# A change to a kernel

A Trainium2 kernel in Tile. Each change is traced through the code before it is run; then its result is given, and at the end why.

## The inputs

From the reference program:

~~~python
D_MODEL = 1024
BATCH = 1
SEQ = 512
DEPTH = 2
GRID_W = 64
CTX_LEN = 256
HEAD_DIM = 64
N_HEADS = D_MODEL // HEAD_DIM
HEADS_A = N_HEADS // 2
HEADS_B = N_HEADS - HEADS_A
GQA_GROUP = 4
KV_A = HEADS_A // GQA_GROUP
KV_B = HEADS_B // GQA_GROUP
WINDOW = 128
Q_BLOCK = 128
HEADS_C = D_MODEL // (2 * HEAD_DIM)
FFN_HIDDEN = ((8 * D_MODEL // 3 + 255) // 256) * 256
ROPE_THETA = 10000.0
EPS = 1e-6
NEG_INF = -1e30
N_EVEN = (DEPTH + 1) // 2
N_ODD = DEPTH // 2
EVEN_IN = (HEADS_A + 2 * KV_A + HEADS_B + 2 * KV_B) * HEAD_DIM
EVEN_OUT = (HEADS_A + HEADS_B) * HEAD_DIM
ODD_IN = 3 * 2 * HEADS_C * HEAD_DIM
ODD_OUT = HEADS_C * 2 * HEAD_DIM
kernel_name = "hybrid_dit_window_axial_diff_prefix"
_drawn_inputs = setup_inputs
def setup_inputs(seed: int = 0) -> dict:
    key = jax.random.key(seed)
    ks = jax.random.split(key, 26)
    f32 = jnp.float32
    def nrm(k, shape, s):
        return jax.random.normal(k, shape, f32) * s
    def gain(k, shape):
        return 1.0 + 0.02 * jax.random.normal(k, shape, f32)
    D, F, d = D_MODEL, FFN_HIDDEN, HEAD_DIM
    return {
        "x": nrm(ks[0], (BATCH, SEQ, D), 1.0),
        "c": nrm(ks[1], (BATCH, D), 1.0),
        "ctx": nrm(ks[2], (BATCH, CTX_LEN, D), 1.0),
        "c_ctx": nrm(ks[3], (D,), 1.0),
        "mod_w": nrm(ks[4], (DEPTH, D, 6 * D), 0.5 * D ** -0.5),
        "mod_b": nrm(ks[5], (DEPTH, 6 * D), 0.02),
        "norm_mix_w": gain(ks[6], (DEPTH, D)),
        "norm_ffn_w": gain(ks[7], (DEPTH, D)),
        "ev_w_in": nrm(ks[8], (N_EVEN, D, EVEN_IN), D ** -0.5),
        "ev_w_out": nrm(ks[9], (N_EVEN, EVEN_OUT, D), EVEN_OUT ** -0.5),
        "ev_qn_a": gain(ks[10], (N_EVEN, d)),
        "ev_kn_a": gain(ks[11], (N_EVEN, d)),
        "ev_qn_b": gain(ks[12], (N_EVEN, d)),
        "ev_kn_b": gain(ks[13], (N_EVEN, d)),
        "ev_sink_a": nrm(ks[14], (N_EVEN, HEADS_A), 0.5),
        "od_w_in": nrm(ks[15], (N_ODD, D, ODD_IN), D ** -0.5),
        "od_w_out": nrm(ks[16], (N_ODD, ODD_OUT, D), ODD_OUT ** -0.5),
        "od_qn": gain(ks[17], (N_ODD, d)),
        "od_kn": gain(ks[18], (N_ODD, d)),
        "od_lq1": nrm(ks[19], (N_ODD, d), 0.1),
        "od_lk1": nrm(ks[20], (N_ODD, d), 0.1),
        "od_lq2": nrm(ks[21], (N_ODD, d), 0.1),
        "od_lk2": nrm(ks[22], (N_ODD, d), 0.1),
        "od_subln": gain(ks[23], (N_ODD, 2 * d)),
        "ffn_w_in": nrm(ks[24], (DEPTH, D, 2 * F), D ** -0.5),
        "ffn_w_out": nrm(ks[25], (DEPTH, F, D), F ** -0.5),
    }
def setup_inputs(seed=0):
    import zlib
    import numpy as np
    out = dict(_drawn_inputs(seed))
    spreads = {}
    factors = {'norm_mix_w': 8.0,
     'norm_ffn_w': 6.625,
     'ev_qn_a': 8.0,
     'ev_kn_a': 8.0,
     'ev_qn_b': 8.0,
     'ev_kn_b': 8.0,
     'ev_sink_a': 8.0,
     'od_qn': 8.0,
     'od_kn': 8.0,
     'od_lq1': 8.0,
     'od_lk1': 8.0,
     'od_lq2': 37.516,
     'od_lk2': 8.0,
     'od_subln': 197.35}
    for name, (base, spread) in spreads.items():
        noise = np.random.default_rng([zlib.crc32(name.encode()), seed]).standard_normal(out[name].shape)
        drawn = base * np.exp(spread * noise) if base else spread * noise
        out[name] = __import__('jax').numpy.asarray(drawn.astype(out[name].dtype))
    for name, factor in factors.items():
        out[name] = (out[name] * factor).astype(out[name].dtype)
    return out
~~~

## The kernel

This version passes the check below. Parts that the changes do not touch are left out, as marked.

~~~python
import math
from contextlib import ExitStack, contextmanager
from itertools import islice
import numpy as np
import concourse.bass as bass
import concourse.tile as tile
from concourse import mybir
from concourse._compat import with_exitstack
F32 = mybir.dt.float32
F32R = mybir.dt.float32r
BF16 = mybir.dt.bfloat16
AF = mybir.ActivationFunctionType
# ... lines 13 to 47 left out
def backbone(es: ExitStack, tc: tile.TileContext, x, c, ctx, c_ctx, mod_w, mod_b, norm_mix_w, norm_ffn_w,
# ... lines 49 to 54 left out
    keep = es.enter_context(tc.tile_pool(name="keep", bufs=1))
# ... lines 56 to 69 left out
        return keep.tile(shape, F32, name=name, tag="raw", bufs=2)
    def acc_tile(name, n=512, one=None):
        if one is None:
# ... lines 73 to 76 left out
    def tr_tile(name, shape, dt=F32, one=None):
        if one is None:
# ... lines 79 to 130 left out
    def mod_steps(l, part, n, new_tile, pool, bank, wide=None, room=("modr", 1)):
        width, pieces = 256, 2
        c0 = part * D + n * width
        ps = p_1.tile([P, width], F32, name="mod", tag=bank) if wide is None else \
# ... lines 135 to 157 left out
    def mod_stream(groups, pool, bank):
# ... lines 159 to 161 left out
        def bank_tile(name, shape):
            one = bank()
            return tr_tile(name, shape) if one is None else p_1.tile(shape, F32, name=name, tag=one)
# ... lines 165 to 214 left out
                for _ in rows.pop():
                    pass
            if full:
                rows.append(sums(full.pop()))
                next(rows[0])
            if len(raws) == 2 or not pieces and raws:
                with behind("evac"):
                    products(*raws.pop(0))
            if pieces:
                load(*pieces.pop(0))
            yield
    def add_mod(l, part, k0, k1, ps, streams):
        mc = modc[l][:, part, k0:k1, 0:streams]
        nc.vector.tensor_tensor(mc, ps, bc(bcol[:, l, part, k0:k1], 2, streams), ALU.add)
        if part in (1, 4):
            f = 0 if part == 1 else 1
            w0 = 16 + 16 * f + 8 * l
            nc.vector.scalar_tensor_tensor(aff[l][:, f, k0:k1, 0:streams], mc, 1.0,
                                           bc(cols[:, w0 + k0:w0 + k1], 2, streams), ALU.add, ALU.mult)
    gmem = {}
    def gate_mem(l, part, i, bank=None):
        ps = tr_tile("gps", [KT, P]) if bank is None else p_1.tile([KT, P], F32, name="gps", tag=bank)
        nc.tensor.transpose(ps, modc[l][:, part, :, i], ident)
        row = small.tile([KT, P], F32, name="grow", tag="grow", bufs=2)
        nc.vector.tensor_copy(row, ps)
        mem = gmem[l, part, i] = dram.tile([KT, P], F32, name="gmem", tag=f"gmem{l}{part}{i}")
        nc.sync.dma_start(mem, row)
    def gate_row(l, part, i, pool):
        if (l, part, i) not in gmem:
            gate_mem(l, part, i)
        g = pool.tile([P, D], F32, name=f"g{i}", tag=f"g{i}")
        with tc.issue_after(turn["load"].ins):
            nc.sync.dma_start(g, dram_rows(gmem[l, part, i].rearrange("k p -> (k p)")))
        return g
    hT = [[keep.tile([P, KT, SEQ], F32R, name=f"hT{j}", tag=f"hT{j}"), None] for j in range(2)]
    def ctx_room(shape, dtype, name):
        return [keep.tile(shape, dtype, name=f"{name}{j}", tag=f"hTc{j}") for j in range(2)]
    def open_ctx():
        for j, new in enumerate(ctx_room([P, KT, TOK - SEQ], F32R, "hTc")):
            hT[j][1] = new
    open_ctx()
    def cols_T(j, s0, s1):
        return hT[j][0][:, :, s0:s1] if s1 <= SEQ else hT[j][1][:, :, s0 - SEQ:s1 - SEQ]
    def tile_T(j, t):
        return cols_T(j, t * P, (t + 1) * P)
    def norm_steps(t, xt, l, f, pool, tags=(("nh", 2), ("nhc", 2)), room=None, bank=tr_tile, to=None, pool_scale=False):
        i = 0 if t < NTX else 1
        h, hc = room or (pool.tile([P, KT, P], F32, name=name, tag=tag, bufs=n)
                         for name, (tag, n) in zip(("nh", "nhc"), tags))
        halves = hc if isinstance(hc, list) else [hc[:, 0:4], hc[:, 4:8]]
        ss = small.tile([P, 1], F32, name="nss", tag="nss")
        xt = xt.rearrange("p (k c) -> p k c", c=P)
        turn["square"] = nc.scalar.activation(h, xt, AF.Square, accum_out=ss)
        r = rsqrt(ss, 1, 1.0 / D, "n")
        if pool_scale:
            turn["pool_scale"] = nc.gpsimd.tensor_scalar(h, xt, r, 1.0, ALU.mult, ALU.mult)
        else:
            turn[f"scaled{t}"] = nc.scalar.activation(h, xt, AF.Copy, scale=r)
        yield
        for g in range(2):
            pt = bank("npt", [P, 4, P])
            for k in range(4):
                turn["npt"] = nc.tensor.transpose(pt[:, k, :], h[:, 4 * g + k, :], ident)
            ks = slice(4 * g, 4 * g + 4)
            for k in range(4):
                kk = 4 * g + k
                sc, sh = aff[l][:, f, kk, i:i + 1], modc[l][:, 3 * f, kk, i:i + 1]
                if g:
                    nc.scalar.activation(halves[g][:, k], pt[:, k, :], AF.Identity, bias=sh, scale=sc)
                else:
                    nc.vector.tensor_scalar(halves[g][:, k], pt[:, k, :], sc, sh, ALU.mult, ALU.add)
            hi, lo = (to(j, g) if to else tile_T(j, t)[:, ks] for j in range(2))
            turn["hi"] = nc.scalar.copy(hi, halves[g])
            (nc.gpsimd if g and not pool_scale else nc.vector).tensor_sub(lo, halves[g], f32(hi))
    def norm_hT(*args, **kw):
        with tc.high_priority(300):
            for _ in norm_steps(*args, **kw):
                pass
    def unit(pool, views, shape, bufs, name, sub=None, new_tile=raw_tile):
        raw = new_tile(shape, name + "r")
# ... lines 295 to 300 stand in the diff
            nc.scalar.copy(hi, raw)
            (sub or nc.vector).tensor_sub(lo, raw, f32(hi))
        return hi, lo
    def load_x(t, back=False):
        xt = keep.tile([P, D], F32, name=f"x{t}", tag="xo", bufs=6)
        src, t0 = (out if back else x, t) if t < NTX else (ctx, t - NTX)
        nc.sync.dma_start(xt, src[0, t0 * P:(t0 + 1) * P, :])
        return xt
    def rope_tables(pool, wq, wk):
        rp = raw_tile([P, NTX, 2, HD], "rp")
        nc.sync.dma_start(rp, rope)
        w = pool.tile([P, 2, HD], F32, name="rw", tag="rw")
        nc.sync.dma_start(w[:, 0, :], dram_rows(wq))
        nc.sync.dma_start(w[:, 1, :], dram_rows(wk))
        nc.vector.tensor_scalar(w[:, 0, :], w[:, 0, :], HD ** -0.5, None, ALU.mult)
        tb = pool.tile([P, 2, NTX, 2, HD], F32, name="rt", tag="rt")
        for j in range(2):
            nc.vector.tensor_tensor(tb[:, j, :, 0, :], rp[:, :, 0, :], bc(w[:, j, :], 1, NTX), ALU.mult)
            sw = swap_pairs(w[:, j, :])
            nc.vector.tensor_tensor(tb[:, j, :, 1, :].rearrange("p t (a b) -> p t a b", b=2),
                                    rp[:, :, 1, :].rearrange("p t (a b) -> p t a b", b=2),
                                    bc(sw, 1, NTX), ALU.mult)
        return w, tb
    def head_tables(pool, wq, wk, nq, nk):
        rp = raw_tile([P, NTX, 2, HD], "rp")
        nc.sync.dma_start(rp, rope)
        n = nq + nk
        w = pool.tile([P, 2, 2, HD], F32, name="rw", tag="rw")
        nc.sync.dma_start(w[:, 0, 0, :], dram_rows(wq))
        nc.sync.dma_start(w[:, 0, 1, :], dram_rows(wk))
        nc.vector.tensor_scalar(w[:, 0, 0, :], w[:, 0, 0, :], HD ** -0.5, None, ALU.mult)
        for j in range(2):
            nc.vector.tensor_copy(w[:, 1, j, :].rearrange("p (a b) -> p a b", b=2), swap_pairs(w[:, 0, j, :]))
        tb = pool.tile([P, NTX, 2, n, HD], F32, name="rt", tag="rt")
        wc = pool.tile([P, n, HD], F32, name="rc", tag="rc")
        for j, h0, m in ((0, 0, nq), (1, nq, nk)):
            nc.vector.tensor_copy(wc[:, h0:h0 + m], bc(w[:, 0, j, :], 1, m))
            for i in range(2):
                wj = bc(bc(w[:, i, j, :], 1, m), 1, NTX)
                nc.vector.tensor_tensor(tb[:, :, i, h0:h0 + m], bc(rp[:, :, i, :], 2, m), wj, ALU.mult)
        return wc, tb
    def rotate_all(raw, h0, n, t, wc, tb, pool):
        sq = pool.tile([P, n * HD], F32, name="sq", tag="qz", bufs=2)
        nc.scalar.activation(sq, raw, AF.Square)
        ss = small.tile([P, n], F32, name="qss", tag="qss")
        nc.vector.tensor_reduce(ss, sq.rearrange("p (h d) -> p h d", d=HD), AX.X, ALU.add)
        r = rsqrt(ss, n, 1.0 / HD, "q")
        y = pool.tile([P, n, HD], F32, name="qy", tag="qy", bufs=2)
        rh = raw.rearrange("p (h d) -> p h d", d=HD)
        if t >= NTX:
            nc.vector.tensor_tensor(y, rh, wc[:, h0:h0 + n], ALU.mult)
            return y, r
        z = pool.tile([P, n, HD], F32, name="qz", tag="qz", bufs=2)
        nc.vector.tensor_tensor(z.rearrange("p h (a b) -> p (h a) b", b=2),
                                swap_pairs(raw), tb[:, t, 1].rearrange("p h (a b) -> p (h a) b", b=2), ALU.mult)
        nc.vector.tensor_tensor(y, rh, tb[:, t, 0], ALU.mult)
        nc.vector.tensor_add(y, y, z)
        return y, r
    def rotate(raw, nq, nk, t, w, tb, pool):
        n = nq + nk
        sq = pool.tile([P, n * HD], F32, name="sq", tag="qz", bufs=2)
        nc.scalar.activation(sq, raw, AF.Square)
        ss = small.tile([P, n], F32, name="qss", tag="qss")
        nc.vector.tensor_reduce(ss, sq.rearrange("p (h d) -> p h d", d=HD), AX.X, ALU.add)
        r = rsqrt(ss, n, 1.0 / HD, "q")
        y = pool.tile([P, n, HD], F32, name="qy", tag="qy", bufs=2)
        rh = raw.rearrange("p (h d) -> p h d", d=HD)
        parts = [p for p in ((0, 0, nq), (1, nq, nk)) if p[2]]
        if t >= NTX:
            for j, h0, m in parts:
                nc.vector.tensor_tensor(y[:, h0:h0 + m], rh[:, h0:h0 + m], bc(w[:, j, :], 1, m), ALU.mult)
            return y, r
        z = pool.tile([P, n, HD], F32, name="qz", tag="qz", bufs=2)
        for j, h0, m in parts:
            sn = tb[:, j, t, 1, :].rearrange("p (a b) -> p a b", b=2)
            nc.vector.tensor_tensor(z[:, h0:h0 + m].rearrange("p h (a b) -> p h a b", b=2),
                                    swap_pairs(rh[:, h0:h0 + m]), bc(sn, 1, m), ALU.mult)
            nc.vector.tensor_tensor(y[:, h0:h0 + m], rh[:, h0:h0 + m], bc(tb[:, j, t, 0, :], 1, m), ALU.mult)
        nc.vector.tensor_add(y, y, z)
        return y, r
# ... lines 381 to 386 left out
    def residual(xt, ps, g, n, pool=None, eng=nc.vector, rb=2):
        tmp = ps if pool is None else pool.tile([P, 512], F32, name="rtmp", tag="rtmp", bufs=rb)
# ... lines 389 to 556 left out
    def weight1(h, u, wh, sub, new_tile=raw_tile):
        def views(raw):
            for j in range(3):
                yield raw[:, :, j * P:(j + 1) * P], od_w_in[
                    0, u * 256:(u + 1) * 256, j * D + h * P:j * D + (h + 1) * P].rearrange("(j p) n -> p j n", p=P)
        return unit(wh, views, [P, 2, 384], WBUF, "wi", sub, new_tile)
# ... lines 563 to 652 left out
    def out_unit(raw, hi, lo, sub, pieces=1):
# ... lines 654 to 662 left out
        for k, raw in enumerate(raws):
            nc.sync.dma_start(raw, ev_w_out[0, k * P:(k + 1) * P, :])
        for raw in raws:
# ... lines 666 to 669 left out
    class OutProj:
# ... lines 671 to 675 left out
        def operand(self, t, parts=((0, 4), (4, 8)), bank=tr_tile):
            ohi, olo = tile_T(0, t), tile_T(1, t)
            if self.l == 0:
                if self.xs[t] is None:
# ... lines 680 to 717 left out
        for th, after in (("1", (last_norm, differences)), ("2", (None, last_difference))):
# ... lines 719 to 729 left out
    def gate_up_blocks(l, N, H, order, first_raw, next_raw, ring, ahead, early, tmp, deep, hid, singles, z, after, done=None):
        raw, sums, ops, psum, tmps = {}, {}, {}, {}, {}
# ... lines 732 to 783 left out
        def bank(f, i):
            if (f, i) not in psum:
                b = i if isinstance(i, int) else i[0]
# ... lines 787 to 862 left out
        held = 2
        g = [gate_row(0, 5, i, pool) for i in range(2)]
        for p, tiles in enumerate(((4, 5, 0), (1, 2, 3))):
# ... lines 866 to 908 left out
        held = 4
# ... lines 910 to 1052 left out
    at = Pool("mix0")
    sink = at.pool.tile([P, 8], F32, name="sink")
    nc.sync.dma_start(sink, dram_rows(ev_sink_a[0]))
    negsink = at.pool.tile([P, 8], F32, name="negsink")
# ... lines 1057 to 1082 left out
    def scores0(i):
        if i not in attend:
            b, t = steps[i]
            attend[i] = attend0(b, t, state, o_t, sink, negsink, at.pool)
# ... lines 1087 to 1095 left out
    def mod_run(n):
        for _ in range(n):
            if mods:
                mod_runs.append(mod_steps(*mods.pop(0), raw_tile, at.pool, "acc0"))
# ... lines 1100 to 1110 left out
    if True:
# ... lines 1112 to 1213 left out
        at.close()
# ... lines 1215 to 1293 left out
    groups.append([(1, 2, n, 1) for n in range(4)])
    streams = {}
    def mod_hook():
        if not streams:
            streams[0] = mod_stream(groups, mods0[0].pool, lambda: "acc1")
        if next(streams[0], True):
            if gates:
                gate_mem(*gates.pop(0), "acc1")
    gates = [(0, 5, 0), (0, 5, 1), (1, 2, 0)]
    def next_raw0(name):
        return ring.pool.tile([P, 4, P], F32, name="wr", tag="wr", bufs=6)
    if True:
        early = [[z[0][:, 4 * a:4 * a + 4, half:] for z in hT] for a in range(2)]
        gate_up_blocks(0, half, H, block_order(last_norm, differences, last_difference, mod_hook), raw_quarters(),
                       next_raw0, ring.pool, 6, early, tmp.pool, 1, hid_stage, singles, one_z, "scaled4", hid_store)
        tmp.close()
        ring.close()
        blkt.close()
        mods0[0].close()
        blk.close()
        out0 = Pool("out0")
        wlo = Pool("wlo", "right")
        whi = Pool("whi", "right")
        wt = Pool("wt", "right")
        mods1 = Pool("mods1", "right")
        late_norms = {}
        def finish_norm(t):
            def call():
                with tc.high_priority(300):
                    for _ in late_norms[t]:
                        pass
            return call
        def done0(t, n):
            if n == 0:
                return
            if t == 0:
                nc.sync.dma_start(out[0, 0:P, :], xs[0])
            if t in (4, 5, 0):
                late_norms[t] = norm_steps(t, xs[t], 1, 0, out0.pool, (("nh", 2), ("nhc", 1)))
                with tc.high_priority(300):
                    next(late_norms[t])
        rows = [[z[0][:, 2 * a:2 * a + 2, :].rearrange("p a (b c) -> p (a b) c", c=256) for z in hT] for a in range(4)]
        places = [(rows[a], [z[:, a].rearrange("p (t c) -> p t c", c=P) for z in t2]) for a in range(4)]
        raws = [f32(z)[:, 4 * half:5 * half].rearrange("p (t c) -> p t c", c=P) for z in rows4]
        turn["pass"] = 0
        streams[1] = mod_stream([[(1, part, n, 1) for n in range(4)] for part in (3, 4, 5)], mods1.pool,
                                lambda: ("acc1", None)[turn["pass"]])
        def mod_hook1(p, f):
            turn["pass"] = p
            if f % 10 < 9 if p == 0 else f > 7:
                next(streams[1], None)
        ws1 = []
        def small_loads():
            with behind("load"):
                ws1.append(lambda_rows(cp))
        def early_weight(u):
            def room(shape, name):
                w = mods1.pool.tile([P, 4, 256], F32, name=name, tag="mw", bufs=3)
                return w.rearrange("p a b -> p (a b)")[:, :768].rearrange("p (j n) -> p j n", j=2)
            return lambda: ws1.append(weight1(0, u, (whi.pool, wlo.pool), nc.gpsimd, room))
        hooks = {(1, 0): [open_ctx], (1, 3): [finish_norm(4)], (1, 5): [finish_norm(5)], (1, 7): [finish_norm(0)],
                 (1, 8): [small_loads], (1, 10): [lambda: ws1.append(head_tables(wt.pool, od_qn[0], od_kn[0], 2, 2))]}
        hooks |= {(1, 12 + 2 * u): [early_weight(u)] for u in range(4)}
        way_out0(xs, hidm, out0.pool, places, raws, mod_hook1, hooks, done0)
    singles.close()
    p_sc = Pool("p_sc1", space=PSUM)
    fp = out0
    mods1.close()
    wp = Pool("mw1", "right")
    wh = (whi.pool, wlo.pool)
    lqk, tabs = ws1[:2]
    del ws1[:2]
    fp.close()
    at = Pool("mix1")
    states = [Pool(f"state{i}") for i in range(3)]
    state = []
    late = []
    count = 0
    def new_head(ws):
        h = len(state)
# ... lines 1374 to 1380 stand in the diff
                yield t
                state[h].sums(t, ps, range(4, KT))
                late.append((count + 5, state[h].finish(t, ps)))
                yield t
    todo = halves()
    def step():
        nonlocal count
        t = next(todo, None)
        count += 1
        return t
    def turned(always=False):
        if late and (always or late[0][0] <= count):
            late.pop(0)[1]()
    def last_norm0(t):
        h, hc = (raw_tile([P, KT, P], "nhc") if t == 2 and i else keep.tile([P, KT, P], F32, name="nh", tag="xo", bufs=6)
                 for i in range(2))
        with tc.high_priority(300):
            for _ in norm_steps(t, xs[t], 1, 0, None, room=(h, hc), pool_scale=True):
                pass
    if True:
        new_head(ws1)
        first = state[0]
        banks = {t: acc_tile("inps") for t in CTX_FIRST[:2]}
        for t in (0, 2):
            two = p_sc.pool.tile([P, 2, 512], F32, name="inps", tag="sc", bufs=2)
            banks.update({t + a: two[:, a, :] for a in range(2)})
        def ready(t):
            late.append((0, first.finish(t, banks[t])))
        for t in CTX_FIRST[:2]:
            first.sums(t, banks[t], range(KT))
            ready(t)
            last_norm0(t - 3)
        first.sums(0, banks[0], range(4))
        last_norm0(3)
        first.sums(0, banks[0], range(4, KT))
        ready(0)
        for u in range(4):
            for t in range(1, NTX):
                first.sums(t, banks[t], range(2 * u, 2 * u + 2))
                if u == 3:
                    ready(t)
            if u > 1:
                turned()
        for i in range(6):
            step()
            if i:
                turned()
        nlam = neg_lambda(lqk, cp)
        with behind("load"):
            subln = at.pool.tile([P, P], F32, name="subln")
            nc.sync.dma_start(subln, dram_rows(od_subln[0]))
            nc.gpsimd.tensor_scalar(subln, subln, 1.0 - LAM_INIT, 1.0, ALU.mult, ALU.mult)
        xs0, xs1 = xs, [None] * NTX
        gate_mem(1, 5, 0)
        o_t = [keep.tile([P, D], F32, name=f"o{t}", tag="xo", bufs=6) for t in range(NTX)]
        xs = xs1
        attend = {}
        def scores(i):
            h, t = divmod(i, NTX)
            attend[i] = attend1(h, t, state[h], o_t, nlam, subln, at.pool)
            next(attend[i])
        def transposed(i):
            next(attend[i])
        def values(i):
            if i in attend:
                for _ in attend.pop(i):
                    pass
        last = 8 * NTX - 5
        ws, raws = [], []
        def wo(hi, lo, sub=nc.vector, pieces=1):
            with behind("exp"):
                ws.append(out_unit(raws.pop(0), hi, lo, sub, pieces))
        def wo_raw(raw=None):
            raws.append(out_load(len(ws) + len(raws), raw_tile([P, D], "wor") if raw is None else raw))
        for i in range(last - 1):
            scores(i)
            if 0 < i < NTX:
                nc.sync.dma_start(out[0, i * P:(i + 1) * P, :], xs0[i])
            step()
            if i:
# ... lines 1461 to 1551 left out
        at.close()
        low = Pool("hid_low")
        hidr = {}
        def slot(name, pool, shape=(P, 4, SEQ), dtype=F32):
# ... lines 1556 to 1629 left out
        g2 = Pool("g2")
# ... lines 1631 to 1666 left out
def kernel(**inputs):
# ... lines 1668 to 1684 left out
    got = tuple(r.results[0][f"out_{i}_dram"] for i in range(len(_OUTS)))
    return got[0]
~~~

## The check

Each version is built for the chip and then run in the instruction-level simulator with its race detector on. The run must end, and the outputs must be finite and agree with the reference within bounds. A version can fail by a data race, a semaphore race, a deadlock, NaN or inf, wrong values, a read of memory that it has not written, or a refusal by the build. The simulator fills memory that was never written with NaN and refuses most reads of bytes that still belong to an earlier tile. Tile gives a tile its slot at its first write; tiles of one tag take their slots in the order in which the code first writes them, while other ready work may be reordered; a deadlock over slots is found when the kernel is built. The race detector takes semaphore waits and drains, with what follows from them, as order. Queue order serves between TensorE's matmuls and transposes, except in the row-tile case below; on another engine it does not order a compute instruction's write after an earlier compute instruction's read, whatever the distance. It also counts as data races, when nothing orders them, two engines on one PSUM bank and 32-partition quadrant, reads included; two matmuls from different row tiles of one tiling mode into one bank and quadrant; and two Pool instructions in which different Q7 cores both read or both write the same 16 partitions, the cores being counted from each operand's start partition. A wait on an engine's compute instruction covers its earlier compute instructions. Most reads of SBUF or PSUM bytes last written under another tensor's name are refused, padding included.

## Change 1, to the kernel above

~~~diff
--- before.py
+++ after.py
@@ -295,6 +295,8 @@
         for dst, src in views(raw):
             turn["load"] = nc.sync.dma_start(dst, src)
         p_hi, p_lo = pool if isinstance(pool, tuple) else (pool, pool)
+        if isinstance(pool, tuple) and p_hi is p_lo:
+            bufs = 1
         hi = p_hi.tile(shape, F32R, name=name + "h", tag="whi", bufs=bufs)
         lo = p_lo.tile(shape, F32R, name=name + "l", tag="wlo", bufs=bufs)
         with behind("pool_scale"):
@@ -1374,7 +1376,7 @@
         state.append(Proj1(h, ws, tabs, wp, states[(7 - h) % 3].pool, at.pool))
     def halves():
         for h in range(1, 8):
-            new_head([weight1(h, u, wh, nc.gpsimd) for u in range(4)])
+            new_head([weight1(h, u, (at.pool, at.pool) if (4 * h + u) % 6 == 5 else wh, nc.gpsimd) for u in range(4)])
             for t in CTX_FIRST:
                 ps = acc_tile("inps", one=0)
                 state[h].sums(t, ps, range(4))
~~~

### Trace

1. Hunk by hunk.
 - Hunk 1, in `unit`: when `pool` is a tuple whose two members are one object, `bufs` becomes 1 for tags `whi` and `wlo`.
 - Hunk 2, in `halves`: the pool argument of `weight1` becomes `(at.pool, at.pool)` when `(4 * h + u) % 6 == 5`, else it stays `wh`. It touches pool `mix1`, tags `whi` and `wlo`, and fewer tiles now come from the `whi` and `wlo` pools. No PSUM bank, index or shape changes.

2. Which units move? For h = 1..7 and u = 0..3, n = 4h+u runs 4..31. The condition holds at n = 5 (h1,u1), 11 (h2,u3), 17 (h4,u1), 23 (h5,u3) and 29 (h7,u1). Head 0 comes from `early_weight` for n = 0..3 and uses `whi.pool` and `wlo.pool`, which are distinct objects, so hunk 1 does not fire there. The same holds for `wh`. A non-tuple pool fails the `isinstance` test and keeps its count.

3. Does `at` name the right pool? `halves` is a generator that reads `at` when it is advanced. `at = Pool("mix1")` stands before `todo = halves()`, and the first `step()` comes after `new_head(ws1)`. The name is closed only by `at.close()` after the omitted lines. Whether every `step()` precedes that is shown in part: heads are created from the loop `for i in range(last - 1)`, with attention of each head, also on `at.pool`, after its projection. Head 7's attention needs its state, so its weights are read before `at` closes.

4. Do hi and lo share bytes once both sit in one pool? `hi = p_hi.tile(..., tag="whi", bufs=bufs)` and `lo = p_lo.tile(..., tag="wlo", bufs=bufs)` have different tags. Tags own separate slots, so there is one slot of 2*384*4 = 3072 bytes for each.

5. Are the new slots written before they are read? `nc.scalar.copy(hi, raw)` writes every element of hi, and `tensor_sub(lo, raw, f32(hi))` on Pool writes all of lo. The three views of `weight1` fill columns 0..383 of raw for both j. The matmuls in `sums` take the tiles from the returned list, so they read the names just written. SBUF operands at all 128 partitions are legal for ScalarE and GpSimd, and the Pool operands start at partition 0, so each core keeps its own 16 partitions, as the Trainium skill's page "GPSIMD Engine Reference" describes.

6. Can one slot deadlock? Trip n = 5: the slot is free. Trip n = 11: the writes need the last reads of unit 5, which are head 1's `sums` over all six tiles. Those are emitted before `halves` advances to h = 2: within a head, `range(4)` and then `range(4, KT)` are issued for each t, and only then comes the next `new_head`. Middle trip n = 17 (head 4) waits for head 2, two heads back. Trip n = 23 (head 5) waits for head 4, n = 29 (head 7) for head 5. Every needed read is earlier in the code than the write that waits for it.

7. Could those earlier reads in turn wait for something emitted after the new weight, such as a `late` entry at `count + 5`? A finish frees a PSUM bank after its sums. A matmul already emitted takes its bank when its code position is reached, so it can only need a finish of an earlier tenant. Which tenant that is depends on the omitted `acc_tile`, but the change alters neither bank counts nor the place of any finish.

8. Does the remaining ring tighten? Ring `whi` in `whi.pool` keeps `WBUF` slots and now skips every sixth unit, so a slot is revisited later in n than before. If `WBUF` were 5 (its line is omitted), n would follow n-6 everywhere, a wait weaker than n-5. For any count, the ring's waits reach at least as far back as they did.

9. Is the write-after-read ordered? The ScalarE write of hi and the Pool write of lo at n = 11 follow PE reads of unit 5. Tile tracks the slot release and puts a semaphore wait on it, and the release depends on all accessors, the Pool read of hi included. Queue order is not relied on.

10. Does it fit? `mix1` grows by 2*3072 = 6144 bytes per partition, while the right-side pools keep their size. The other tiles of `mix1`, the states and `WBUF` are omitted, so the total cannot be formed. Whether `mix1` already has a `whi` tag is also unseen; the printed `subln` tile and `attend1` calls show none.

11. Weighing. No race, uninitialised read or slot cycle follows from the printed lines, and the arithmetic is unchanged. The only open risk is the 6 KiB of space, a build refusal if it bites. The riskiest new access is the ScalarE write of unit 11 into the single `mix1` slot, closed by head 1's `sums` all standing before `new_head` of head 2. The forecast is a pass.

Verdict before the run: it passes the check (chance of passing: 76 in 100).

### Result

The version passed the check. It also gave the right result on a Trainium2 chip.

## Why change 1 passed

A near version deadlocked:

~~~text
DeadlockException: Deadlock detected!
Tile wdh_19169 (needed by I-19171, InstTensorCopy from kernel.py::303) is waiting for a slot of tag 'whi' of pool 'g2' (bufs=1); all of that tag's slots are held by wdh_19159.
Tile wdr_19187 (needed by I-19188, InstDMACopy from kernel.py::296) is waiting for a slot of tag 'raw' of pool 'keep' (bufs=2); all of that tag's slots are held by wdr_19167, wdr_19177.
If the tiles on a line above must be live at the same time, raise bufs= for their tag or give some of them another tag.
  line 1684, in kernel: with _tile.TileContext(nc, schedule_with_timeline_sim=True) as tc:
~~~

From that version to this one:

~~~diff
--- before.py
+++ after.py
@@ -296,5 +296,5 @@
             turn["load"] = nc.sync.dma_start(dst, src)
         p_hi, p_lo = pool if isinstance(pool, tuple) else (pool, pool)
-        if p_hi is p_lo:
+        if isinstance(pool, tuple) and p_hi is p_lo:
             bufs = 1
         hi = p_hi.tile(shape, F32R, name=name + "h", tag="whi", bufs=bufs)
~~~

The easiest break was the scope of `bufs = 1`. `p_hi, p_lo = pool if isinstance(pool, tuple) else (pool, pool)` makes the two names one object for every caller that hands over a single pool. The test `isinstance(pool, tuple) and p_hi is p_lo` therefore fires, among the printed callers, only for `(at.pool, at.pool)`, and single-pool callers keep their own count.

The near version tested `p_hi is p_lo` alone. Its message shows tag `whi` of pool `g2` at `bufs=1`, held by wdh_19159, while the copy I-19171 into wdh_19169 waits. Raw tiles wdr_19167 and wdr_19177 then hold both `raw` slots, so the load I-19188 waits too. Likely the last reader of wdh_19159 comes after work that needs those later weights; the `g2` call is left out.

In `mix1` one slot is enough. Units 5, 11, 17, 23 and 29 take it, each in a later head than the one before. `new_head` of a head is reached only after the generator has issued all `sums` of the head before, so the old tile's readers stand earlier in the code than the write that needs the slot. The deciding rule: a tag deadlocks when all its slots are held, a needed tile waits for one, and the holders' last readers must wait for work that needs that tile.

The trace in hindsight. The forecast was right. Step 2 decided it with "A non-tuple pool fails the `isinstance` test and keeps its count", and step 6 closed the reuse of the single slot. Recounted: units 5, 11, 17, 23, 29; 3072 bytes per tile, 6144 for the pair. Step 3 is wrong in one detail: head 1 is created by the first `step()` of `for i in range(6)`, before the loop `for i in range(last - 1)`. Its conclusion stands, since that call also comes after `at = Pool("mix1")`. Step 7 left the bank order to the omitted `acc_tile`, step 8 used a supposed `WBUF`, step 10 left the space total and a possible earlier `whi` tag in `mix1` open, and step 3 leaned on the omitted lines before `at.close()`. The pass settles that the build finds room and no slot cycle; the chip run gave the right result. Step 2 did not say what losing the guard would cost.

To carry over. When a shared helper gets a smaller `bufs` under a condition, list every kind of caller that meets it, including those whose single pool is expanded into a pair, and check for each that the old tile's last reader stands before the next tile's first write.
